# A change to a kernel

A Trainium2 kernel in raw Bass. Each change is traced through the code before it is run; then its result is given, and at the end why.

## The inputs

From the reference program:

~~~python
D_MODEL = 2048
BATCH = 1
SEQ = 256
DEPTH = 2
N_EVEN = (DEPTH + 1) // 2
N_ODD = DEPTH // 2
EPS = 1e-6
ROPE_BASE = 10000.0
S5_WIDTH = 512
S5_GROUP = 16
S5_GROUPS = S5_WIDTH // S5_GROUP
S5_STATE = 64
RET_HEADS = 6
RET_HEAD_DIM = 256
RET_WIDTH = RET_HEADS * RET_HEAD_DIM
RET_CHUNK = 128
EVEN_IN = S5_WIDTH + 4 * RET_WIDTH
MLA_HEADS = 16
MLA_NOPE = 128
MLA_ROPE = 64
MLA_V = 128
MLA_Q_RANK = 512
MLA_KV_RANK = 512
MLA_DOWN = MLA_Q_RANK + MLA_KV_RANK + MLA_ROPE
ATTN_BLOCK = 128
D_FF = 5632
CONV_WIDTH = 3
kernel_name = "hybrid_s5_retention_mla_convffn"
~~~

The reference program's inputs, by name, type and shape:

~~~text
x: float32 [1, 256, 2048]
ln_mix_even: float32 [1, 2048]
w_in_even: float32 [1, 2048, 6656]
s5_lambda_re: float32 [1, 32, 64]
s5_lambda_im: float32 [1, 32, 64]
s5_log_dt: float32 [1, 32]
s5_b_re: float32 [1, 32, 64, 16]
s5_b_im: float32 [1, 32, 64, 16]
s5_c_re: float32 [1, 32, 16, 64]
s5_c_im: float32 [1, 32, 16, 64]
s5_d: float32 [1, 512]
s5_glu_w: float32 [1, 512, 512]
s5_glu_b: float32 [1, 512]
ret_norm: float32 [1, 1536]
w_out_even: float32 [1, 2048, 2048]
ln_mix_odd: float32 [1, 2048]
mla_w_down: float32 [1, 2048, 1088]
mla_q_norm: float32 [1, 512]
mla_w_uq: float32 [1, 512, 3072]
mla_kv_norm: float32 [1, 512]
mla_w_ukv: float32 [1, 512, 4096]
w_out_odd: float32 [1, 2048, 2048]
ln_ffn: float32 [2, 2048]
ffn_w_up: float32 [2, 2048, 11264]
ffn_conv_w: float32 [2, 3, 11264]
ffn_conv_b: float32 [2, 11264]
ffn_w_down: float32 [2, 5632, 2048]
ln_final: float32 [2048]
~~~

## The kernel

This version passes the check below. Parts that the changes do not touch are left out, as marked.

~~~python
import math
from contextlib import ExitStack
import numpy as np
import concourse.bass as bass
from concourse import mybir
P = 128
T = 256
D = 2048
KD = D // P
S5W, S5G, S5H, S5P = 512, 32, 16, 64
RH, RD = 6, 256
MH, MN, MR, MV = 16, 128, 64, 128
# ... lines 13 to 16 left out
GS = FS // 2
# ... lines 18 to 31 left out
UPP, DNP = 8 * GS, 8 * 8
F0_P0, F0_E0 = OE_P0 + 32, OE_E0 + 8
MD_P0, MD_E0 = F0_P0 + 2 * (UPP + DNP), F0_E0 + 2 * (2 * GS + 8)
MP_P0 = MD_P0 + 18
OO_P0, OO_E0 = MP_P0 + 32, MD_E0 + 5
F1_P0, F1_E0 = OO_P0 + 32, OO_E0 + 8
END_P = F1_P0 + 2 * (UPP + DNP)
def at(c, s=0, r=None):
    return c if r is None else r * s + c
def build(nc, A, out):
# ... lines 42 to 46 left out
    with ctx:
# ... lines 48 to 115 left out
        QS = sb("QS", [P, T], fp32, odd)
# ... lines 117 to 119 left out
        QX = sb("QX", [P, T], fp32, odd)
        QRp = sb("QRp", [P, T], fp32, odd)
        KX = sb("KX", [P, T], fp32, odd)
        KRz = sb("KRz", [P, 2, T], fp32, odd)
# ... lines 124 to 151 left out
        bank_free = sem("bank_free")
# ... lines 153 to 172 left out
        def _(sp):
# ... lines 174 to 177 left out
            def stream(name, p0, units, n, base=0):
                u0, w = p0 // 2, A[name]
                turns = units // 4
                with sp.Fori(0, turns) as r:
# ... lines 182 to 197 left out
            with sp.Fori(0, 12) as r:
# ... lines 199 to 208 left out
            with sp.Fori(0, 3) as r:
# ... lines 210 to 277 left out
        sw_done = sem("sw_done")
# ... lines 279 to 281 left out
        qx_ready = sem("qx_ready")
        qr_ready = sem("qr_ready")
# ... lines 284 to 299 left out
        def _(act):
# ... lines 301 to 349 left out
            def even_head(r, h0, s5, glu=False):
# ... lines 351 to 366 left out
                def stage():
                    if h0 == 1:
                        act.wait_ge(bank_free, 2)
# ... lines 370 to 376 left out
                def phasor_products(b, k, j):
# ... lines 378 to 382 left out
                    for m in range(2):
                        blk = slice(m0 + m, m0 + m + 1) if r is None else ds(r * 4 + (m0 + m), 1)
# ... lines 385 to 423 left out
                act.wait_ge(bank_free, at(e0 + 2, 4, r))
                act.activation(Vr[:, 0, :], PS[:, pair(e0 + 2), 0:T], ACT.Copy, scale=rtok[:, 0:1])
                act.activation(Vr[:, 1, :], PS[:, pair(e0 + 2) + 1, 0:T], ACT.Copy, scale=rtok[:, 1:2]).then_inc(bank_free, 1)
# ... lines 427 to 449 left out
            def root_and_gate(r, g):
                act.wait_ge(ovar_ready, at(g + 1, 1, r))
                act.activation(nwt[:, 1, :], nwt[:, 0, :], ACT.Sqrt).then_inc(osd_ready, 1)
                act.wait_ge(bank_free, at(6 + 4 * g, 4, r))
# ... lines 454 to 460 left out
            with act.Fori(0, 2) as r:
# ... lines 462 to 464 left out
            root_and_gate(None, 5)
            round_y(None, 5)
            def out_projection(n, p0):
                with act.Fori(0, 3) as r:
                    for i in range(2):
                        splits(p0 + 4 * i + 4, 8, r)
                        round_x(n, i, 2, r)
                splits(p0 + 28)
                round_x(n, 6)
                splits(p0 + 32, kinds=("std",) * 3)
                round_x(n, 7)
                split(p0 + 35, 0, None)
            def feed_forward(layer, n, p0, e0):
                for half in range(2):
                    p = p0 + half * (UPP + DNP)
                    e = e0 + half * (2 * GS + 8)
                    s0 = (2 * layer + half) * GS
                    def up(r, j0, kinds, first, last=False):
                        q = p + 8 * j0
                        if first:
                            first_step(n, q + 4)
                        else:
                            splits(q + 4, 8, r)
                        splits(q + 8, 8, r, kinds)
                        act.wait_ge(cws_ready, at(s0 + j0 + 1, 1, r))
                        act.wait_ge(bank_free, at(e + 2 * j0 + 2, 2, r))
                        for t in range(2):
                            ins = act.activation(cvo[:, 1, t, :], apad[:, 1, t, 2:T + 2], ACT.Identity,
                                                 bias=cws[:, 4 * t + 11:4 * t + 12], scale=cws[:, 4 * t + 10:4 * t + 11])
                        ins.then_inc(vc_ready, 1)
                        if last:
                            split(q + 12, 0, None, "down")
                        act.wait_ge(cv_ready, at(s0 + j0 + 1, 1, r))
                        if s0 + j0:
                            act.wait_ge(hid_ready, at(s0 + j0, 1, r))
                        act.activation(sg[:, :, :], cvo[:, 0, :, :], ACT.Silu).then_inc(silu_ready, 1)
                        if last:
                            split(q + 13, 0, None, "down")
                        act.wait_ge(hid_ready, at(s0 + j0 + 1, 1, r))
                        if r is None:
                            dh = YF[:, 2 * j0:2 * j0 + 2, 0:T]
                        else:
                            dh = YF[:, ds(r * 2 + 2 * j0, 2), 0:T]
                        act.activation(dh, hid[:, :, :], ACT.Copy).then_inc(hh_ready, 1)
                    up(None, 0, ("std",) * 4, half == 0)
                    with act.Fori(0, GS - 2) as r:
                        up(r, 1, ("std",) * 4, False)
                    up(None, GS - 1, ("down",) * 4, False, True)
                    q = p + UPP
                    splits(q + 6, kinds=("down",) * 6)
                    if half == 1 and n < 3:
                        round_x(n + 1, 0)
                    with act.Fori(0, 3) as r:
                        for i in (1, 2):
                            splits(q + 8 * i + 4, 16, r, ("down",) * 8)
                            if half == 1 and n < 3:
                                round_x(n + 1, i, 2, r)
                    splits(q + 60, kinds=("down",) * 4)
                    if half == 0:
                        splits(q + 64)
                    elif n < 3:
                        splits(q + 64, kinds=("std",) * 3)
                        round_x(n + 1, 7)
                        split(q + 67, 0, None)
            out_projection(1, OE_P0)
            act.wait_ge(piece_done, F0_P0)
            act.wait_ge(bank_free, F0_E0)
            act.dma_start(cw[:, :, :], A["conv"][0, :, :, :]).then_inc(conv_in, 16)
            feed_forward(0, 1, F0_P0, F0_E0)
            act.wait_ge(piece_done, MD_P0)
            act.wait_ge(bank_free, MD_E0)
            act.dma_start(caus[:, :], A["caus"]).then_inc(odd_loads, 16)
            act.dma_start(mcos[:, :], A["mcos"]).then_inc(odd_loads, 16)
            act.dma_start(msin[:, :], A["msin"]).then_inc(odd_loads, 16)
            def csquare(j):
                act.wait_ge(bank_free, MD_E0 + (2 + j if j else 1))
                if j >= 2:
                    act.wait_ge(csum_done, j - 1)
                act.activation(txn[:, j % 2, :, :], C8[:, 2 * j:2 * j + 2, :], ACT.Square).then_inc(csq_ready, 1)
            def croot(w):
# ... lines 545 to 553 stand in the diff
            q = MD_P0
            splits(q + 4, kinds=("std",) * 2)
            root(2)
            splits(q + 6)
# ... lines 558 to 565 stand in the diff
            csquare(2)
            split(q + 18, 0, None)
            round_c(0)
            round_c(1)
            split(q + 19, 0, None)
            round_c(2)
            split(q + 20, 0, None, "uq")
            csquare(3)
            round_c(3)
            split(q + 21, 0, None, "uq")
            def exponentials(r, c0):
                for h in range(2):
                    act.wait_ge(mx_ready, at(2 * c0 + h + 1, 4, r))
                    act.activation(Sc[:, h, 0:P], Sc[:, h, 0:P], ACT.Exp, bias=st8[:, h, 0:1],
                                   accum_out=st8[:, h, 2:3])
                    act.activation(Sc[:, h, P:3 * P], Sc[:, h, P:3 * P], ACT.Exp, bias=st8[:, h, 1:2],
                                   accum_out=st8[:, h, 3:4]).then_inc(ex_ready, 1)
            def attended(r, c0):
                for h in range(2):
                    act.wait_ge(pt_done, at(2 * c0 + h + 1, 4, r))
                    act.activation(PT[:, h, :], PS[:, 6 + h, 0:3 * P], ACT.Copy).then_inc(pt_ready, 1)
                act.wait_ge(at_done, at(c0 + 1, 2, r))
                dy = YO[:, 2 * c0:2 * c0 + 2, 0:T] if r is None else YO[:, ds(r * 4 + 2 * c0, 2), 0:T]
                act.activation(dy, PS[:, 3, :].rearrange("p (a t) -> p a t", a=2), ACT.Copy).then_inc(ah_ready, 1)
            def keys(r, c0):
                if c0:
                    act.wait_ge(sc_done, at(2 * c0, 4, r))
                act.activation(KN[:, :, :], PS[:, 3:5, 0:T], ACT.Copy).then_inc(kb_free, 1)
# ... lines 594 to 601 stand in the diff
            def pair_body(r, c0, last=False):
                p0 = MP_P0 + 4 * c0
                splits(p0 + 2, 8, r, ("std",) * 2)
                act.wait_ge(piece_done, at(p0 + 2, 8, r))
                query_rope(r, c0)
                exponentials(r, c0 - 1)
                splits(p0 + 4, 8, r, ("std", "std") if last else ("uq", "uq"))
                act.wait_ge(piece_done, at(p0 + 4, 8, r))
                keys(r, c0)
                attended(r, c0 - 1)
                copy_values()
            act.wait_ge(piece_done, MP_P0 + 2)
            keys(None, 0)
            copy_values()
            croot(1)
            splits(MP_P0 + 4, kinds=("uq", "uq"))
            act.wait_ge(piece_done, MP_P0 + 4)
            query_rope(None, 0)
            pair_body(None, 1)
            with act.Fori(0, 2) as r:
                pair_body(r, 2)
                pair_body(r, 3)
            pair_body(None, 6)
            pair_body(None, 7, True)
            splits(OO_P0 + 2, kinds=("std",) * 2)
            exponentials(None, 7)
            attended(None, 7)
            out_projection(3, OO_P0)
            act.wait_ge(piece_done, F1_P0)
            act.wait_ge(bank_free, F1_E0)
            act.dma_start(cw[:, :, :], A["conv"][1, :, :, :]).then_inc(conv_in, 16)
            feed_forward(1, 3, F1_P0, F1_E0)
            act.wait_ge(bank_free, F1_E0 + 2 * (2 * GS + 8))
            act.activation(lot, H[:, 14:16, :], ACT.Square).then_inc(last_sq, 1)
            act.wait_ge(var_ready, 5)
            act.activation(nwt[:, 1, 0:2], nwt[:, 0, 0:2], ACT.Sqrt).then_inc(sd_ready, 1)
            act.wait_ge(fin_norm, 2)
            act.activation(rn[:, :], PS[:, 6, 0:T], ACT.Copy).then_inc(rn_ready, 1)
            for k in range(8):
                j = (0, 5, 1, 2, 6, 3, 4, 7)[k]
                if j < FINAL_DVE:
                    act.wait_ge(fin_ready, j + 1)
                else:
                    act.wait_ge(fin_pool, j - FINAL_DVE + 1)
                act.dma_start(out[:, 2 * j:2 * j + 2, :], H[:, 2 * j:2 * j + 2, :]).then_inc(stored, 16)
            act.wait_ge(stored, 16 * 8)
        @block.vector
        def _(dve):
            V = nc.vector
            def split(p, s, r, kind="std"):
                u = p // 2
                off, n = geometry(kind, p)
                dve.wait_ge(hi_ready, at(p + 1, s, r))
                V.tensor_tensor(lo[:, p % SLOTS, 0:n], raw[:, u % SLOTS, off:off + n], f(hi[:, p % SLOTS, 0:n]),
                                ALU.subtract).then_inc(lo_ready, 1)
            def splits(p, s=0, r=None, kinds=("std",) * 4):
                for i, k in enumerate(kinds):
                    split(p + i, s, r, k)
            def add_residual(p_end, e, sp_, se, r, j0, n=None):
                dve.wait_ge(piece_done, at(p_end, sp_, r))
                b = pair(e)
                h = H[:, 2 * j0:2 * j0 + 2, :] if r is None else H[:, ds(r * 4 + 2 * j0, 2), :]
                V.tensor_tensor(h, h, PS[:, b:b + 2, 0:T], ALU.add).then_inc(bank_free, 1)
                if n == 4:
                    dve.drain()
                    for t in range(2):
                        c = VEC["g_fin"] + 2 * j0 + t
                        ht, g, k = ((H[:, 2 * j0 + t, :], vec[:, c:c + 1], XF[:, 2 * j0 + t, :]) if r is None else
                                    (H[:, ds(r * 4 + (2 * j0 + t), 1), :].rearrange("p a t -> p (a t)"),
                                     vec[:, ds(r * 4 + c, 1)],
                                     XF[:, ds(r * 4 + (2 * j0 + t), 1), :].rearrange("p a t -> p (a t)")))
                        V.tensor_scalar(k, ht, g, None, ALU.mult)
                elif n is not None:
                    dve.drain()
                    x_pair(n, j0, r)
                    x_low(n, j0, r)
            def x_pair(n, j, r=None):
                c = (VEC["g_even"], VEC["g_ffn"], VEC["g_odd"], VEC["g_ffn"] + KD)[n] + 2 * j
                for t in range(2):
                    if r is None:
# ... lines 682 to 691 left out
            def scale_banks(d, p_end, e, sp_=0, r=None):
                dve.wait_ge(piece_done, at(p_end, sp_, r))
                b = pair(e)
                V.tensor_tensor(d, PS[:, b:b + 2, 0:T], rn2, ALU.mult).then_inc(bank_free, 1)
# ... lines 696 to 830 left out
            def even_head(r, h0, s5, glu=False):
# ... lines 832 to 834 left out
                def rotate(d, p_end, e):
# ... lines 836 to 840 left out
                    V.tensor_tensor(rb, PS[:, b:b + 2, 0:T], sinR[:, :].unsqueeze(1).broadcast_to([P, 2, T]),
                                    ALU.mult).then_inc(bank_free, 1)
# ... lines 843 to 923 left out
            with dve.Fori(0, 2) as r:
# ... lines 925 to 931 left out
            def out_projection(n, p0, e0):
                with dve.Fori(0, 3) as r:
# ... lines 934 to 941 left out
            def feed_forward(layer, n, p0, e0):
                for half in range(2):
# ... lines 944 to 974 left out
                        else:
                            y = YF[:, ds(r * 2 + 2 * j0, 2), :]
                        V.tensor_tensor(y[:, :, T:2 * T], hid[:, :, :], f(y[:, :, 0:T]), ALU.subtract).then_inc(hl_ready, 1)
                    up(None, 0, ("std",) * 4, half == 0)
                    with dve.Fori(0, GS - 2) as r:
                        up(r, 1, ("std",) * 4, False)
                    up(None, GS - 1, ("down",) * 4, False, True)
                    q = p + UPP
                    ed = e + 2 * GS
                    m = n + 1 if half == 1 else None
                    splits(q + 6, kinds=("down",) * 6)
                    add_residual(q + 8, ed, 0, 0, None, 0, m)
                    with dve.Fori(0, 3) as r:
                        for i in (1, 2):
                            splits(q + 8 * i + 4, 16, r, ("down",) * 8)
                            add_residual(q + 8 * i + 8, ed + i, 16, 2, r, i, m)
                    splits(q + 60, kinds=("down",) * 4)
                    if half == 0:
                        splits(q + 64)
                    elif n < 3:
                        splits(q + 64, kinds=("std",) * 3)
                    add_residual(q + 64, ed + 7, 0, 0, None, 7, m)
                    if half == 1 and n < 3:
                        split(q + 67, 0, None)
            out_projection(1, OE_P0, OE_E0)
            V.memset(apad[:, :, :, 0:2], 0.0)
            feed_forward(0, 1, F0_P0, F0_E0)
            def cnorm(w):
                dve.wait_ge(csum_done, w + 2)
                if w == 0:
                    inv_rms(PS[:, 6, 0:T], RANK, cvar_ready, csd_ready, 1, out_=rc[:, :])
                else:
                    V.tensor_scalar(nwt[:, 0, 0:2], PS[:, 7, 0:2], 1.0 / RANK, EPS, ALU.mult, ALU.add).then_inc(cvar_ready, 1)
                    dve.wait_ge(csd_ready, 2)
                    newton(rct[:, 2:4], nwt[:, 2, 0:2], nwt[:, 0, 0:2], nwt[:, 1, 0:2])
                    V.tensor_scalar(rct[:, 0:2], rct[:, 2:4], (MN + MR) ** -0.5, None, ALU.mult)
            def c_pair(j):
                g = VEC[("kvn", "qn")[j // 2]] + 2 * (j % 2)
                for t in range(2):
                    o, x, w = cn[:, j % 2, t, :], C8[:, 2 * j + t, :], vec[:, g + t:g + t + 1]
                    if j < 2:
                        ins = V.scalar_tensor_tensor(out=o, in0=x, scalar=w, in1=rc[:, :], op0=ALU.mult, op1=ALU.mult)
                    else:
                        ins = V.tensor_scalar(o, x, w, None, ALU.mult)
                ins.then_inc(ct_ready, 1)
            def c_low(j):
                dve.wait_ge(ch_ready, j + 1)
                V.tensor_tensor(CS[:, 2 * j:2 * j + 2, T:2 * T], cn[:, j % 2, :, :], f(CS[:, 2 * j:2 * j + 2, 0:T]),
                                ALU.subtract).then_inc(cl_ready, 1)
            def rotary(dst_, x, swapped):
                dve.drain()
                V.tensor_tensor(rt[:, 0, :], x, mcos[:, :], ALU.mult)
                dve.wait_ge(sw_done, swapped)
                V.tensor_tensor(rt[:, 1, :], QS[:, :], msin[:, :], ALU.mult)
                dve.drain()
                for d, rows in dst_:
                    ins = V.tensor_tensor(d[rows, :], rt[rows, 0, :], rt[rows, 1, :], ALU.add)
                ins.then_inc(qr_ready, 1)
            def c_banks(j):
                scale_banks(C8[:, 2 * j:2 * j + 2, :], MD_P0 + (6 + 4 * j if j else 4), MD_E0 + (1 + j if j else 0))
            q = MD_P0
            splits(q + 4, kinds=("std",) * 2)
            root(2)
            c_banks(0)
            splits(q + 6)
            dve.wait_ge(piece_done, q + 6)
            V.tensor_tensor(KX[:, :], PS[:, pair(MD_E0 + 1), 0:T], rn[:, :], ALU.mult).then_inc(bank_free, 1)
            splits(q + 10)
            c_banks(1)
            upper, lower = slice(0, MR), slice(MR, 2 * MR)
            V.memset(KRz[lower, 0, :], 0.0)
            V.memset(KRz[upper, 1, :], 0.0)
            splits(q + 14, kinds=("std",) * 3)
            cnorm(0)
            split(q + 17, 0, None)
            c_banks(2)
            c_pair(0)
            c_pair(1)
            split(q + 18, 0, None)
            c_low(0)
# ... lines 1055 to 1061 stand in the diff
            split(q + 20, 0, None, "uq")
            c_banks(3)
            dve.drain()
            c_pair(3)
            c_low(3)
            split(q + 21, 0, None, "uq")
            def masked_scores(r, c0):
                for h in range(2):
                    dve.wait_ge(sc_done, at(2 * c0 + h + 1, 4, r))
                    if c0:
                        dve.wait_ge(pt_done, at(2 * c0 + h - 1, 4, r))
                    for qt, cols in enumerate((slice(0, P), slice(P, 3 * P))):
                        V.scalar_tensor_tensor(out=Sc[:, h, cols], in0=PS[:, 6 + h, cols], scalar=rct[:, qt:qt + 1],
                                               in1=caus[:, cols], op0=ALU.mult, op1=ALU.add)
                    dve.drain()
                    V.tensor_reduce(st8[:, h, 0:1], Sc[:, h, 0:P], AX.X, ALU.max, negate=True)
                    V.tensor_reduce(st8[:, h, 1:2], Sc[:, h, P:3 * P], AX.X, ALU.max, negate=True).then_inc(mx_ready, 1)
            def probabilities(r, c0):
                for h in range(2):
                    dve.wait_ge(ex_ready, at(2 * c0 + h + 1, 4, r))
                    V.reciprocal(st8[:, h, 4:6], st8[:, h, 2:4])
                    dve.drain()
                    V.tensor_scalar(Sc[:, h, 0:P], Sc[:, h, 0:P], st8[:, h, 4:5], None, ALU.mult)
                    V.tensor_scalar(Sc[:, h, P:3 * P], Sc[:, h, P:3 * P], st8[:, h, 5:6], None, ALU.mult)\
                        .then_inc(pn_ready, 1)
            def attended_low(r, c0):
                dve.wait_ge(ah_ready, at(c0 + 1, 2, r))
                y = YO[:, 2 * c0:2 * c0 + 2, :] if r is None else YO[:, ds(r * 4 + 2 * c0, 2), :]
                V.tensor_tensor(y[:, :, T:2 * T], PS[:, 3, :].rearrange("p (a t) -> p a t", a=2), f(y[:, :, 0:T]),
                                ALU.subtract).then_inc(al_ready, 1)
            def queries(r, c0):
                dve.wait_ge(qx_ready, at(c0 + 1, 2, r))
                V.tensor_copy(QN[:, :, :], PS[:, 0:2, 0:T]).then_inc(qn_ready, 1)
            def pair_body(r, c0, last=False):
                p0 = MP_P0 + 4 * c0
                splits(p0 + 2, 8, r, ("std",) * 2)
                masked_scores(r, c0 - 1)
# ... lines 1099 to 1110 stand in the diff
                pair_body(r, 3)
            pair_body(None, 6)
            pair_body(None, 7, True)
            splits(OO_P0 + 2, kinds=("std",) * 2)
            masked_scores(None, 7)
            probabilities(None, 7)
            attended_low(None, 7)
            out_projection(3, OO_P0, OO_E0)
            V.memset(apad[:, :, :, 0:2], 0.0)
            feed_forward(1, 3, F1_P0, F1_E0)
            dve.wait_ge(sum_done, 5)
            V.tensor_scalar(nwt[:, 0, 0:2], PS[:, 7, 0:2], 1.0 / D, EPS, ALU.mult, ALU.add).then_inc(var_ready, 1)
            dve.wait_ge(sd_ready, 5)
            token_norm()
            dve.wait_ge(fin_norm, 1)
            for j in range(FINAL_DVE):
                V.tensor_tensor(H[:, 2 * j:2 * j + 2, :], XF[:, 2 * j:2 * j + 2, :],
                                PS[:, 7, T:2 * T].unsqueeze(1).broadcast_to([P, 2, T]), ALU.mult).then_inc(fin_ready, 1)
        @block.gpsimd
        def _(pool):
            G = nc.gpsimd
            def sum_squares(n, e, pairs=KD // 2):
                pool.wait_ge(sum_done, n)
                pool.drain()
                G.memset(acc[:, :, :], 0.0)
                with pool.Fori(0, pairs) as r:
                    pool.drain()
                    pool.wait_ge(bank_free, r + (e + 1))
                    h = H[:, ds(r * 2, 2), :]
                    G.tensor_tensor(sq[:, :, :], h, h, ALU.mult)
                    pool.drain()
                    G.tensor_tensor(acc[:, :, :], acc[:, :, :], sq[:, :, :], ALU.add)
                pool.drain()
                G.memset(mark[:, :], 0.0).then_inc(ssq_ready, 1)
            def s5_magnitude():
                lre, lim, ldt = (vec[:, VEC[k]:VEC[k] + KD] for k in ("lre", "lim", "ldt"))
                def tt(o, a, b, op):
                    G.tensor_tensor(o, a, b, op)
                    pool.drain()
                def ts(o, a, s1, s2, o1, o2=None):
                    if o2 is None:
                        G.tensor_scalar(o, a, s1, None, o1)
                    else:
                        G.tensor_scalar(o, a, s1, s2, o1, o2)
                    pool.drain()
                def stt(o, a, s, b, o1, o2):
                    ts(col(14), a, s, None, o1)
                    tt(o, col(14), b, o2)
                def exp(o, z, a, b, c):
                    ts(o, z, -150.0, 130.0, ALU.max, ALU.min)
                    ts(a, o, 1.4426950408889634, MAGIC, ALU.mult, ALU.add)
                    ts(a, a, -MAGIC, None, ALU.add)
                    stt(b, a, -0.693359375, o, ALU.mult, ALU.add)
                    stt(b, a, 2.12194440e-4, b, ALU.mult, ALU.add)
                    ts(o, b, 1.0 / 5040, None, ALU.mult)
                    for k in (720, 120, 24, 6, 2, 1):
                        stt(o, o, 1.0 / k, b, ALU.add, ALU.mult)
                    ts(o, o, 1.0, None, ALU.add)
                    ts(b, a, -126.0, 127.0, ALU.max, ALU.min)
                    tt(a, a, b, ALU.subtract)
                    for e_ in (b, a):
                        ts(c, e_, 127.0, 8388608.0, ALU.add, ALU.mult)
                        G.tensor_copy(pti, c)
                        pool.drain()
                        tt(o, o, pti.bitcast(fp32), ALU.mult)
                exp(col(0), ldt, col(5), col(6), col(7))
                tt(col(2), lim, col(0), ALU.mult)
                tt(col(8), lre, col(0), ALU.mult)
                exp(mag[:, :], col(8), col(5), col(6), col(7))
                G.memset(mark[:, :], 0.0).then_inc(th_ready, 1)
            def s5_powers():
                a, b = col(20), col(21)
                pool.wait_ge(ph_ready, 1)
                for l in range(7):
                    pr, pi_ = ph[:, l, 0, :], ph[:, l, 1, :]
                    G.tensor_tensor(a, pr, pr, ALU.mult)
                    G.tensor_tensor(b, pi_, pi_, ALU.mult)
                    pool.drain()
                    G.tensor_tensor(ph[:, l + 1, 0, :], a, b, ALU.subtract)
                    pool.drain()
# ... lines 1191 to 1205 left out
                for l in range(5):
                    n = 1 << l
                    c, s_ = (ph[:, l, ri, :].unsqueeze(1).unsqueeze(3).broadcast_to([P, 2, KD, n]) for ri in range(2))
                    ins = double(E32, n, (g1m[:, :, :, 0:n], g2m[:, :, :, 0:n]), c, s_)
                ins.then_inc(near_ready, 1)
                pool.drain()
            def phasors(k, h0, r):
                m = 4 * h0 + 2 * k
                e = E[:, k]
                if h0:
                    pool.wait_ge(z_ready, at(2 * h0 + k - 1, 2, r))
                G.tensor_copy(e[:, :, :, 0:32], E32[:, :, m:m + 2, :] if r is None else E32[:, :, ds(r * 4 + m, 2), :])
                for j in range(3):
                    n = 32 << j
                    pool.wait_ge(prod_ready, at(6 * h0 + 3 * k + j + 1, 6, r))
                    G.tensor_tensor(e[:, 0, :, n:2 * n], g1[:, 0, :, 0:n], g2[:, 1, :, 0:n], ALU.subtract)
                    G.tensor_tensor(e[:, 1, :, n:2 * n], g1[:, 1, :, 0:n], g2[:, 0, :, 0:n], ALU.add).then_inc(comb_done, 1)
            def rotate_in(k, h0, r):
                m = 4 * h0 + 2 * k
                pool.drain()
                pool.wait_ge(bu_copied, at(m + 2, 4, r))
                if m:
                    pool.wait_ge(c_done, at(m // 2, 2, r))
                G.tensor_copy(magst[:, :], mag[:, m:m + 2] if r is None else mag[:, ds(r * 4 + m, 2)])
                e = E[:, k]
                G.tensor_tensor(sT1, sB, e[:, 0:1].broadcast_to([P, 2, 2, T]), ALU.mult)
                G.tensor_tensor(sT2, sB, e[:, 1:2].broadcast_to([P, 2, 2, T]), ALU.mult)
                pool.drain()
                G.tensor_tensor(sB[:, 0], sT1[:, 0], sT2[:, 1], ALU.add)
                G.tensor_tensor(sB[:, 1], sT1[:, 1], sT2[:, 0], ALU.subtract).then_inc(w_ready, 1)
            def s5_chunk(h0, r):
                phasors(0, h0, r)
                rotate_in(0, h0, r)
                pool.wait_ge(cst_in, at(16 * h0 + 16, 16, r))
                G.tensor_tensor(Cst[:, :, 2, :], Cst[:, :, 0, :], minus[:, 0:1].unsqueeze(2).broadcast_to([P, 4, 32]),
                                ALU.mult)
                G.tensor_tensor(Cst[:, :, 1, :], Cst[:, :, 1, :], minus[:, 0:1].unsqueeze(2).broadcast_to([P, 4, 32]),
                                ALU.mult).then_inc(cneg_ready, 1)
                phasors(1, h0, r)
                rotate_in(1, h0, r)
            G.memset(minus[:, :], -1.0)
            pool.wait_ge(small_in, 16)
            s5_magnitude()
            s5_powers()
            first_phasors()
            s5_chunk(0, None)
            with pool.Fori(0, 3) as r:
                s5_chunk(1, r)
            def feed_forward(layer, n, e0):
                for half in range(2):
                    e = e0 + half * (2 * GS + 8)
                    s0 = (2 * layer + half) * GS
                    if half == 0:
                        pool.wait_ge(conv_in, 16 * (layer + 1))
                        pool.wait_ge(rn_ready, layer + 1)
                    def convolve(r, j0):
                        s = GS * half + j0
                        if s0 + j0:
                            pool.wait_ge(hid_ready, at(s0 + j0, 1, r))
                        src = cw[:, s, :] if r is None else cw[:, ds(r + s, 1), :].rearrange("p a c -> p (a c)")
                        G.tensor_copy(cws[:, :], src).then_inc(cws_ready, 1)
                        pool.drain()
                        pool.wait_ge(bank_free, at(e + 2 * j0 + 1, 2, r))
                        w = lambda i: cws[:, 0:8].rearrange("p (t c) -> p t c", t=2)[:, :, i:i + 1].broadcast_to([P, 2, T])
                        for i in (1, 0):
                            G.tensor_tensor(ctmp[:, i, :, :], apad[:, 0, :, i:T + i], w(i), ALU.mult)
                        for t in range(2):
                            G.tensor_scalar(cvo[:, 0, t, :], apad[:, 0, t, 2:T + 2], cws[:, 4 * t + 2:4 * t + 3],
                                            cws[:, 4 * t + 3:4 * t + 4], ALU.mult, ALU.add)
                        pool.drain()
                        G.tensor_tensor(cvo[:, 0], cvo[:, 0], ctmp[:, 1], ALU.add)
                        pool.drain()
                        G.tensor_tensor(cvo[:, 0], cvo[:, 0], ctmp[:, 0], ALU.add).then_inc(cv_ready, 1)
                    if s0 == 0:
                        convolve(None, 0)
                        with pool.Fori(0, GS - 1) as r:
                            convolve(r, 1)
                    else:
                        with pool.Fori(0, GS) as r:
                            convolve(r, 0)
                sum_squares(n, e0 + 4 * GS + 8, 8 if n < 4 else 7)
# ... lines 1287 to 1292 stand in the diff
                G.tensor_tensor(H[:, 2 * j:2 * j + 2, :], XF[:, 2 * j:2 * j + 2, :], rnb, ALU.mult).then_inc(fin_pool, 1)
        @block.tensor
        def _(pe):
            mm = nc.tensor.matmul
            def tile(p, k, n, c, width=256):
                o = k * width + c
                return hi[:, p % SLOTS, o:o + P], lo[:, p % SLOTS, o:o + P]
            def by_high(bank, wh, x, first):
                mm(PS[:, bank, 0:T], wh, x[:, 0:T], start=first, stop=False)
                mm(PS[:, bank, 0:T], wh, x[:, T:2 * T], start=False, stop=False)
            def by_low(bank, wl, x, last):
                return mm(PS[:, bank, 0:T], wl, x[:, 0:T], start=False, stop=last)
            def piece(p, s, r):
                pe.wait_ge(lo_ready, at(p + 1, s, r))
            def std_piece(p, i, bank, mov, s=0, r=None, nk=4, pieces=4):
                pe.wait_ge(hi_ready, at(p + 1, s, r))
                for ft in range(2):
                    for k in range(nk):
                        kk = i * nk + k
                        wh, _ = tile(p, k, nk, ft * P)
                        by_high(bank + ft, wh, mov(kk), kk == 0)
                piece(p, s, r)
                for ft in range(2):
                    for k in range(nk):
                        _, wl = tile(p, k, nk, ft * P)
                        ins = by_low(bank + ft, wl, mov(i * nk + k), i == pieces - 1 and k == nk - 1)
                ins.then_inc(piece_done, 1)
            def step(p, e, mov, s=0, se=0, r=None, before=None, after=None):
                if e >= 2:
                    pe.wait_ge(bank_free, at(e - 1, se, r))
                for i in range(4):
                    if before:
                        before(i)
                    std_piece(p + i, i, pair(e), mov, s, r)
                    if after:
                        after(i)
            XSk = lambda k: XS[:, k, :]
            def norm_sum(n):
                pe.wait_ge(ssq_ready, n)
                mm(PS[:, 7, 0:T], ones[:, :], acc[:, 0, :], start=True, stop=False)
                mm(PS[:, 7, 0:T], ones[:, :], acc[:, 1, :], start=False, stop=True).then_inc(sum_done, 1)
            def final_norm():
                pe.wait_ge(ssq_ready, 4)
                for tt in range(2):
                    for t in range(4):
                        if tt == 0 and t == 2:
                            pe.wait_ge(last_sq, 1)
                        ins = mm(PS[:, 7, tt:tt + 1], sums[:, t, tt * P:(tt + 1) * P], ones[:, 0:1], start=t == 0, stop=t == 3)
                ins.then_inc(sum_done, 1)
                pe.wait_ge(diag_ready, 1)
                for bank, o in ((7, T), (6, 0)):
                    for tt in range(2):
                        ins = mm(PS[:, bank, o + tt * P:o + (tt + 1) * P], ones[:, :], rdiag[:, tt, :], start=True, stop=True)
                    ins.then_inc(fin_norm, 1)
            def x_squares(c):
                pe.wait_ge(sq_ready, c + 1)
                for k in range(4):
                    ins = mm(PS[:, 7, 0:T], ones[:, :], (sT1, sT2)[c % 2][:, k // 2, k % 2, :], start=c == 0 and k == 0,
                             stop=c == 3 and k == 3)
                ins.then_inc(sq_added if c < 3 else sum_done, 1)
            def x_split(n):
                return lambda i: pe.wait_ge(xl_ready, 8 * n + 2 * i + 2)
            pe.wait_ge(ones_set, 1)
            for p in range(8):
                if p % 2 == 0:
                    x_split(0)(p // 2)
                std_piece(p, p // 2, pair(p % 2), XSk)
                for c in {1: (0,), 3: (1,), 4: (2, 3)}.get(p, ()):
                    x_squares(c)
            pe.wait_ge(small_in, 32)
            pe.wait_ge(bank_free, 1)
            for t in range(2):
                ins = mm(PS[:, 7, T + t:T + t + 1], rn[:, t * P:(t + 1) * P], ident[:, 0:1], start=True, stop=True)
            ins.then_inc(rt_done, 1)
            def b_transposed():
                pe.wait_ge(bb_ready, 1)
                pe.wait_ge(rt_ready, 1)
                ob = sT1.rearrange("p a b t -> p (a b t)").rearrange("p (a m) -> p a m", a=2)
                for k in range(KR):
                    for ri in range(2):
# ... lines 1373 to 1376 left out
            def even_head(r, h0, s5, glu=False):
# ... lines 1378 to 1420 left out
                pe.wait_ge(bank_free, at(e0 + 1, 4, r))
# ... lines 1422 to 1452 left out
                def after_g(i):
                    if i == 1:
                        pe.wait_ge(pm_ready, H_(1, 1))
                        pe.wait_ge(bank_free, at(e0 + 3, 4, r))
# ... lines 1457 to 1473 left out
            with pe.Fori(0, 2) as r:
# ... lines 1475 to 1479 left out
            def out_projection(p0, e0, mov, before):
                step(p0, e0, mov, before=before)
                step(p0 + 4, e0 + 1, mov)
                with pe.Fori(0, 3) as r:
                    for i in range(2, 4):
                        step(p0 + 4 * i, e0 + i, mov, 8, 2, r)
            def feed_forward(layer, n, p0, e0):
                for half in range(2):
# ... lines 1488 to 1495 left out
                    with pe.Fori(0, GS // 2) as r:
# ... lines 1497 to 1499 left out
                    def down(i0, r):
                        pe.wait_ge(bank_free, at(ed + i0 - 1, 2, r))
# ... lines 1502 to 1518 left out
                    with pe.Fori(0, 3) as r:
# ... lines 1520 to 1535 left out
            step(q, MD_E0, XSk, before=x_split(2), after=lambda i: norm_sum(2) if i == 2 else None)
            for i in range(2):
                pc = q + 4 + i
                piece(pc, 0, None)
                if i == 0:
                    pe.wait_ge(bank_free, MD_E0)
                for k in range(8):
                    by_high(pair(MD_E0 + 1), hi[:, pc % SLOTS, k * P:(k + 1) * P], XS[:, 8 * i + k, :], 8 * i + k == 0)
                for k in range(8):
                    ins = by_low(pair(MD_E0 + 1), lo[:, pc % SLOTS, k * P:(k + 1) * P], XS[:, 8 * i + k, :], 8 * i + k == KD - 1)
# ... lines 1546 to 1554 left out
            step(q + 6, MD_E0 + 2, XSk, after=lambda i: c_squares(0) if i == 2 else None)
            step(q + 10, MD_E0 + 3, XSk, after=lambda i: c_squares(1) if i == 2 else None)
            step(q + 14, MD_E0 + 4, XSk)
            def queries(p0, c0, r):
                if c0:
                    pe.wait_ge(lo_ready, at(p0 + 2, 8, r))
                    pe.wait_ge(qn_ready, at(c0, 2, r))
                    pe.wait_ge(qx_ready, at(c0, 2, r))
                else:
                    pe.wait_ge(lo_ready, p0 + 4)
                    pe.wait_ge(bank_free, MD_E0 + 5)
# ... lines 1566 to 1576 left out
            def keys_values(p0, c0, r):
                if c0 == 0:
                    pe.wait_ge(lo_ready, p0 + 2)
                    pe.wait_ge(cl_ready, 2)
                    pe.wait_ge(bank_free, MD_E0 + 4)
# ... lines 1582 to 1602 left out
            def scores(c0, r):
                pe.wait_ge(kb_free, at(c0 + 1, 2, r))
                pe.wait_ge(qr_ready, at(c0 + 2, 2, r))
                for h in range(2):
                    if c0:
                        pe.wait_ge(pt_ready, at(2 * c0 + h - 1, 4, r))
                    for qt in range(2):
# ... lines 1610 to 1612 left out
                        ins = mm(o, QRp[:, qt * P:(qt + 1) * P], KRz[:, h, 0:n], start=False, stop=True)
# ... lines 1614 to 1637 left out
            with pe.Fori(0, 2) as r:
# ... lines 1639 to 1733 left out
~~~

## The check

Each version is built for the chip and then run in the instruction-level simulator with its race detector on. The run must end, and the outputs must be finite and agree with the reference within bounds. A version can fail by a data race, a semaphore race, a deadlock, NaN or inf, wrong values, a read of memory that it has not written, or a refusal by the build. The simulator fills memory that was never written with NaN and refuses most reads of bytes that still belong to an earlier tile. The race detector takes semaphore waits and drains, with what follows from them, as order. Queue order serves between TensorE's matmuls and transposes, except in the row-tile case below; on another engine it does not order a compute instruction's write after an earlier compute instruction's read, whatever the distance. It also counts as data races, when nothing orders them, two engines on one PSUM bank and 32-partition quadrant, reads included; two matmuls from different row tiles of one tiling mode into one bank and quadrant; and two Pool instructions in which different Q7 cores both read or both write the same 16 partitions, the cores being counted from each operand's start partition. A wait on an engine's compute instruction covers its earlier compute instructions. Most reads of SBUF or PSUM bytes last written under another tensor's name are refused, padding included.

## Change 1, to the kernel above

~~~diff
--- before.py
+++ after.py
@@ -545,9 +545,6 @@
                 n = (T, 2)[w]
                 act.wait_ge(cvar_ready, w + 1)
                 act.activation(nwt[:, 1, 0:n], nwt[:, 0, 0:n], ACT.Sqrt).then_inc(csd_ready, 1)
-            def swap_halves(x):
-                for i in range(4):
-                    act.dma_start(QS[32 * i:32 * i + 32, :], x[32 * (i ^ 1):32 * (i ^ 1) + 32, :]).then_inc(sw_done, 16)
             def round_c(j):
                 act.wait_ge(ct_ready, j + 1)
                 act.activation(CS[:, 2 * j:2 * j + 2, 0:T], cn[:, j % 2, :, :], ACT.Copy).then_inc(ch_ready, 1)
@@ -558,8 +555,6 @@
             csquare(0)
             splits(q + 10)
             csquare(1)
-            act.wait_ge(bank_free, MD_E0 + 2)
-            swap_halves(KX)
             splits(q + 14, kinds=("std",) * 3)
             croot(0)
             split(q + 17, 0, None)
@@ -594,8 +589,6 @@
             def query_rope(r, c0):
                 act.wait_ge(qr_ready, at(c0 + 1, 2, r))
                 act.activation(QX[:, :], PS[:, 2, 0:T], ACT.Copy).then_inc(qx_ready, 1)
-                act.wait_ge(qx_ready, at(c0 + 1, 2, r))
-                swap_halves(QX)
             def copy_values():
                 act.activation(V2[:, :, :], PS[:, 5, :].rearrange("p (a t) -> p a t", a=2),
                                ACT.Copy).then_inc(v2_ready, 1)
@@ -1055,7 +1048,7 @@
             c_low(1)
             split(q + 19, 0, None)
             dve.wait_ge(odd_loads, 48)
-            rotary([(KRz[:, 0, :], upper), (KRz[:, 1, :], lower)], KX[:, :], 64)
+            rotary([(KRz[:, 0, :], upper), (KRz[:, 1, :], lower)], KX[:, :], 32)
             dve.drain()
             c_pair(2)
             c_low(2)
@@ -1099,12 +1092,12 @@
                 queries(r, c0)
                 probabilities(r, c0 - 1)
                 splits(p0 + 4, 8, r, ("std", "std") if last else ("uq", "uq"))
-                rotary([(QRp, slice(0, P))], QX[:, :], at(64 * (c0 + 2), 128, r))
+                rotary([(QRp, slice(0, P))], QX[:, :], at(32 * (c0 + 2), 64, r))
                 attended_low(r, c0 - 1)
             cnorm(1)
             splits(MP_P0 + 4, kinds=("uq", "uq"))
             queries(None, 0)
-            rotary([(QRp, slice(0, P))], QX[:, :], 128)
+            rotary([(QRp, slice(0, P))], QX[:, :], 64)
             pair_body(None, 1)
             with dve.Fori(0, 2) as r:
                 pair_body(r, 2)
@@ -1287,6 +1280,21 @@
             sum_squares(1, OE_E0)
             feed_forward(0, 2, F0_E0)
             sum_squares(3, OO_E0)
+            def swap_halves(x):
+                a, b = (t[:, :].rearrange("(a s p) t -> a s p t", a=2, s=2) for t in (QS, x))
+                for s in range(2):
+                    pool.dma_start(a[:, s], b[:, 1 - s]).then_inc(sw_done, 16)
+            pool.wait_ge(bank_free, MD_E0 + 2)
+            swap_halves(KX)
+            pool.wait_ge(qr_ready, 1)
+            pool.wait_ge(qx_ready, 1)
+            swap_halves(QX)
+            pool.wait_ge(qx_ready, 2)
+            swap_halves(QX)
+            with pool.Fori(0, 3) as r:
+                for c in (2, 3):
+                    pool.wait_ge(qx_ready, at(c + 1, 2, r))
+                    swap_halves(QX)
             feed_forward(1, 4, F1_E0)
             pool.wait_ge(rn_ready, 3)
             for j in range(FINAL_DVE, 8):
~~~

### Trace

1. The hunks in order.
 - ACT, first hunk: `swap_halves` is removed. It was four DMAs of 32 partitions, `QS` from `x`, each adding 16 to `sw_done`, 64 per swap.
 - ACT, second hunk: `act.wait_ge(bank_free, MD_E0 + 2)` and `swap_halves(KX)` are removed.
 - ACT, third hunk: in `query_rope` the wait on `qx_ready` and `swap_halves(QX)` are removed.
 - DVE: the `rotary` thresholds on `sw_done` go from 64 to 32 (KX), from `at(64 * (c0 + 2), 128, r)` to `at(32 * (c0 + 2), 64, r)`, and from 128 to 64.
 - Pool: a new `swap_halves` of two DMAs over rearranged views of `QS` and `x`, 32 per swap. It is called once for KX, twice for QX, then in `pool.Fori(0, 3)` over c = 2, 3. The block stands between `sum_squares(3, OO_E0)` and `feed_forward(1, 4, F1_E0)`.

2. Counts. One swap adds 2 × 16 = 32. The KX rotary waits for 32, and the first QX rotary for 64. `pair_body(None, 1)` waits for 32 × 3 = 96. In the loop, c0 = 2 waits for 128 at r = 0 and 192 at r = 1; c0 = 3 waits for 160 and 224. After it, c0 = 6 waits for 256 and c0 = 7 for 288. Pool issues 1 + 2 + 3 × 2 = 9 swaps, and 9 × 32 = 288. The totals agree.

3. Pool's QX waits. `at(c + 1, 2, r)` gives 3, 4 at r = 0, 5, 6 at r = 1 and 7, 8 at r = 2. `query_rope` increments `qx_ready` once per pair, eight times in all. Each wait has its increment, on count alone.

4. Reuse of QS and QX. Could a swap overwrite `QS` while the previous rotary still reads it? ACT waits `qr_ready` at c0 + 1 before writing `QX`, and `rotary` increments `qr_ready` after reading `QS` and drains between the two. Pool's wait on `qx_ready` c0 + 1 therefore carries that order. For the first QX swap Pool also waits `qr_ready` 1 explicitly. Nor can two swaps share the semaphore in flight, because each rotary waits the full 32 before the next `qx_ready` can arise. That closes the semaphore race.

5. Removed waits on ACT. The dropped `bank_free >= MD_E0 + 2` guarded the KX read; Pool now holds the same wait. The dropped `qx_ready` wait served only the DMA that read `QX`. The remaining ACT code reads neither `QS` nor `KX` in the printed lines, so nothing on ACT loses its order there.

6. The new access pattern. `"(a s p) t -> a s p t"` with a = 2, s = 2 gives p = 32. `a[:, s]` then has dim 0 stepping 64 partitions, count 2, and dim 1 stepping one whole partition, count 32. The Trainium skill's page "DMA: Bandwidth & Descriptors" states that an SBUF-side pattern whose non-leading dim steps whole partitions builds and runs but mis-addresses: the DGE takes the partition from dim 0 only and applies later steps inside that partition's row. Here a row of `[P, T]` fp32 is 1024 B, so 32 such steps cover 32 KiB of the same partition, well past the tensor. If these DMAs ran, bytes of other tensors would be read and overwritten. Whether they run at all depends on Pool's place in its queue.

7. Place in Pool's queue: what must finish before the first swap? `sum_squares(1, OE_E0)` and `feed_forward(0, 2, F0_E0)` belong to earlier phases. The latter ends in `sum_squares(2, F0_E0 + 4 * GS + 8)`, whose bank counts end at F0_E0 + 4·GS + 16 = MD_E0, since `MD_E0 = F0_E0 + 2 * (2 * GS + 8)`. That is reached before the odd layer.

8. Next on Pool is `sum_squares(3, OO_E0)`. It waits `sum_done` 3, which `norm_sum(2)` supplies in `step(q, MD_E0, ...)`. Then its loop, at r = 0, executes `pool.wait_ge(bank_free, r + (e + 1))`, that is `bank_free >= OO_E0 + 1`. With `OO_E0 = MD_E0 + 5` this is MD_E0 + 6.

9. Who raises `bank_free` past MD_E0? On DVE: `c_banks(0)` to MD_E0 + 1, the KX multiply to + 2, `c_banks(1)` to + 3, `c_banks(2)` to + 4, `c_banks(3)` to + 5. The five slots between MD_E0 and OO_E0 are thus used up. The sixth is the first `add_residual` of `out_projection(3, OO_P0, OO_E0)`, after all attention on DVE. The printed attention code (`exponentials`, `attended`, `keys`, `masked_scores`, `probabilities`) increments other semaphores, not `bank_free`.

10. Does DVE get there? After `c_low(1)` and `split(q + 19, 0, None)` it reaches `rotary(..., KX[:, :], 32)`, which executes `dve.wait_ge(sw_done, 32)`. `c_banks(3)` stands after it. So DVE stops with `bank_free` at MD_E0 + 4, two short of what Pool needs. `sw_done` is incremented only by `swap_halves`, whose ACT copy is gone and whose Pool copy stands after `sum_squares(3, OO_E0)`.

11. Is there another way round the ring? Pool's instructions are traced in one stream, and the semaphore waits hold the issuing sequencer, so the swap DMAs cannot overtake the loop. ACT reaches `csquare(3)`, which waits `bank_free` at MD_E0 + 5, and stops too. PE needs `qr_ready` from the blocked rotary before the scores. No printed line breaks the cycle: Pool waits for DVE's output projection, and DVE waits for Pool's KX swap.

12. Remaining check: SBUF operands on a Pool DMA without cast or transpose are allowed, and no new buffer is allocated. A build refusal of the pattern in step 6 is possible, but the skill describes it as building, so it ranks below.

13. Weighing: the cycle of steps 8 to 11 holds on every schedule and is met before any rearranged DMA is issued. The mis-addressed pattern is a second fault that would not be reached. The version is expected to hang, with DVE on `sw_done` 32 and Pool on `bank_free` OO_E0 + 1.

Verdict before the run: it deadlocks (chance of passing: 2 in 100).

### Result

The version was refused by the build.

~~~text
AssertionError: Cannot rearrange SBTensorHandle or PSumTensorHandle across different partitions
  line 1122, in build: @block.gpsimd
  line 1288, in _: swap_halves(KX)
  line 1284, in swap_halves: a, b = (t[:, :].rearrange("(a s p) t -> a s p t", a=2, s=2) for t in (QS, x))
  line 1284, in <genexpr>: a, b = (t[:, :].rearrange("(a s p) t -> a s p t", a=2, s=2) for t in (QS, x))
~~~

## Trying a fix

Step 6 names the faulty pattern: line 1284 splits 128 partitions as a, s, p, and the build refuses it from line 1288. Four plain DMAs of 32 partitions restore 64 counts per swap. Steps 8 to 11 name the deadlock behind it: swaps must precede `sum_squares(3, OO_E0)`.

~~~diff
--- before.py
+++ after.py
@@ -1049,5 +1049,5 @@
             split(q + 19, 0, None)
             dve.wait_ge(odd_loads, 48)
-            rotary([(KRz[:, 0, :], upper), (KRz[:, 1, :], lower)], KX[:, :], 32)
+            rotary([(KRz[:, 0, :], upper), (KRz[:, 1, :], lower)], KX[:, :], 64)
             dve.drain()
             c_pair(2)
@@ -1093,10 +1093,10 @@
                 probabilities(r, c0 - 1)
                 splits(p0 + 4, 8, r, ("std", "std") if last else ("uq", "uq"))
-                rotary([(QRp, slice(0, P))], QX[:, :], at(32 * (c0 + 2), 64, r))
+                rotary([(QRp, slice(0, P))], QX[:, :], at(64 * (c0 + 2), 128, r))
                 attended_low(r, c0 - 1)
             cnorm(1)
             splits(MP_P0 + 4, kinds=("uq", "uq"))
             queries(None, 0)
-            rotary([(QRp, slice(0, P))], QX[:, :], 64)
+            rotary([(QRp, slice(0, P))], QX[:, :], 128)
             pair_body(None, 1)
             with dve.Fori(0, 2) as r:
@@ -1280,9 +1280,7 @@
             sum_squares(1, OE_E0)
             feed_forward(0, 2, F0_E0)
-            sum_squares(3, OO_E0)
             def swap_halves(x):
-                a, b = (t[:, :].rearrange("(a s p) t -> a s p t", a=2, s=2) for t in (QS, x))
-                for s in range(2):
-                    pool.dma_start(a[:, s], b[:, 1 - s]).then_inc(sw_done, 16)
+                for i in range(4):
+                    pool.dma_start(QS[32 * i:32 * i + 32, :], x[32 * (i ^ 1):32 * (i ^ 1) + 32, :]).then_inc(sw_done, 16)
             pool.wait_ge(bank_free, MD_E0 + 2)
             swap_halves(KX)
@@ -1296,4 +1294,5 @@
                     pool.wait_ge(qx_ready, at(c + 1, 2, r))
                     swap_halves(QX)
+            sum_squares(3, OO_E0)
             feed_forward(1, 4, F1_E0)
             pool.wait_ge(rn_ready, 3)
~~~

Plain slices keep every access inside its partitions, and nine swaps of 64 give 576, the last rotary's threshold. Pool now issues them before it waits for `bank_free` OO_E0 + 1, so the ring is open. The `qx_ready` waits still order reuse of `QS` and `QX`. The remaining risk is a left-out tensor that shares bytes with `QS` and was ordered only through ACT; the waits of DVE before MD_E0 + 2 likely cover it. Chance of passing: 85 in 100.

The patched version passed the check.

The run confirms the plain slices and the earlier place in Pool's queue together, though not on a chip; neither was tested alone, so the deadlock is not proven by a run. The patch cures the fault for the check and keeps the swaps on Pool. It gives up the halved DMA count. Leaving the slices on ACT would also build, but undo the move. The forecast's remark on tensors sharing bytes with `QS` guessed at left-out lines.

## Why change 1 failed

The builder does not let a rearrange of a raw Bass SBUF tensor (an `SBTensorHandle`) split its partition axis, and it stops before `pool.dma_start` is made. The rule is the builder's own: "DMA: Bandwidth & Descriptors" in the Trainium skill describes such a view as building and mis-addressing, and this builder never gets that far. Before the change, ACT's four slices each covered 32 consecutive partitions with one free dim, so no such view was needed.

On a chip. The build refuses this version, so no program exists and nothing reaches a chip.

The trace in hindsight. Step 12 went wrong: "A build refusal of the pattern in step 6 is possible, but the skill describes it as building, so it ranks below." Whether `rearrange` accepts a split of the partition axis was assumed from a page about the DMA pattern. The printed rearranges of SBUF and PSUM tensors, such as `"p a t -> p (a t)"`, keep p first and regroup only free dims; the new one was alone in splitting it. The last sentence of step 6 fails for the same reason: the build had to accept the view before Pool's place in its queue could matter. Step 13 should also have put anything met while building ahead of a hang.

Step 11 is wrong about ACT: it would stop at `round_c(2)`, whose `ct_ready` 3 needs `c_pair(2)` after the blocked rotary, before `csquare(3)`.

The ring of steps 8 to 10 still follows from the printed waits, provided that no left-out line raises `bank_free` or `sw_done` in this phase, but was not run. The patched version does not have it: `sum_squares(3, OO_E0)` now stands after all the swaps.

To carry over. When a change writes a rearrange on an SBUF or PSUM tensor of raw Bass (an `SBTensorHandle` or `PSumTensorHandle`), check whether it rearranges across partitions, as a split of the partition axis does, because this builder refuses that before any instruction using the view is made. When work moves onto another engine's queue, check that no wait ahead of it needs that work's own result.
